# A change to a kernel

A Trainium2 kernel in raw Bass. Each change is traced through the code before it is run; then its result is given, and at the end why.

## The inputs

From the reference program:

~~~python
D_MODEL = 1024
BATCH = 1
SEQ = 256
DEPTH = 2
GRID_W = 64
CTX_LEN = 256
N_EVEN = (DEPTH + 1) // 2
N_ODD = DEPTH // 2
MLSTM_HEADS = 4
MLSTM_DQK = 64
MLSTM_DV = 128
MLSTM_CHUNK = 64
HGRN_HEADS = 4
HGRN_DK = 128
HGRN_DV = 128
HGRN_CHUNK = 32
HYENA_WIDTH = 512
HYENA_GROUPS = 8
HYENA_ORDER = 2
HYENA_EMB = 33
HYENA_FILTER_HIDDEN = 64
HYENA_SHORT = 3
HYENA_TARGET = 1e-2
HYENA_FAST_PCT = 0.3
HYENA_SLOW_PCT = 1.5
RET_HEADS = 4
RET_DQK = 128
RET_DV = 128
RET_CHUNK = 64
ROPE_BASE = 10000.0
N_EXPERTS = 64
TOP_K = 8
EXPERT_HIDDEN = 256
SHARED_HIDDEN = 256
ROUTED_SCALE = 2.5
MOE_BLOCK = 128
DEEPNORM_ALPHA = (2 * DEPTH) ** 0.25
DEEPNORM_BETA = (8 * DEPTH) ** -0.25
EPS = 1e-5
NEG_BIG = -1e30
MLSTM_SPLITS = (MLSTM_HEADS * MLSTM_DQK, MLSTM_HEADS * MLSTM_DQK, MLSTM_HEADS * MLSTM_DV, MLSTM_HEADS * MLSTM_DV, 4 * MLSTM_HEADS)
HGRN_SPLITS = (HGRN_HEADS * HGRN_DK, HGRN_HEADS * HGRN_DV, HGRN_HEADS * HGRN_DK, HGRN_HEADS * HGRN_DK, HGRN_HEADS * HGRN_DV)
~~~

The reference program's inputs, by name, type and shape:

~~~text
x: float32 [1, 256, 1024]
c: float32 [1, 1024]
ctx: float32 [1, 256, 1024]
c_ctx: float32 [1024]
ada_w: float32 [2, 1024, 6144]
ada_b: float32 [2, 6144]
ln_w: float32 [2, 2, 1024]
ln_b: float32 [2, 2, 1024]
even_w_in: float32 [1, 1024, 4112]
mlstm_gate_b: float32 [1, 4, 4]
mlstm_norm_w: float32 [1, 512]
hgrn_lb: float32 [1, 512]
hgrn_norm_w: float32 [1, 512]
even_w_out: float32 [1, 1024, 1024]
odd_w_in: float32 [1, 1024, 3584]
hy_conv_w: float32 [1, 3, 1536]
hy_conv_b: float32 [1, 1536]
hy_f_w1: float32 [1, 33, 64]
hy_f_b1: float32 [1, 64]
hy_f_w2: float32 [1, 64, 64]
hy_f_b2: float32 [1, 64]
hy_f_w3: float32 [1, 64, 64]
hy_f_b3: float32 [1, 64]
hy_f_freq: float32 [1, 64]
hy_f_wout: float32 [1, 64, 2048]
hy_skip: float32 [1, 2, 512]
hy_norm_w: float32 [1, 512]
ret_log_decay: float32 [1, 2, 4]
ret_norm_w: float32 [1, 512]
odd_w_out: float32 [1, 1024, 1024]
router_w: float32 [2, 1024, 64]
router_bias: float32 [2, 64]
exp_w1: float32 [2, 64, 1024, 256]
exp_w3: float32 [2, 64, 1024, 256]
exp_w2: float32 [2, 64, 256, 1024]
sh_w1: float32 [2, 1024, 256]
sh_w3: float32 [2, 1024, 256]
sh_w2: float32 [2, 256, 1024]
~~~

## The kernel

This version passes the check below. Parts that the changes do not touch are left out, as marked.

~~~python
import math
from contextlib import ExitStack
import numpy as np
import concourse.bass as bass
from concourse import mybir
P = 128
D = 1024
KT = D // P
T = 512
NT = T // P
CTX = 256
LAT = 256
TW = 512
HEADS = 4
CHUNK = 32
NCH = T // CHUNK
# ... lines 17 to 50 left out
def shape_tables():
# ... lines 52 to 55 left out
    same = (i[:, None] // CHUNK) == (i[None, :] // CHUNK)
    chunk_of = (i[:, None] // CHUNK == np.arange(P // CHUNK)[None, :]).astype(np.float32)
    iota = np.broadcast_to(np.arange(P, dtype=np.float32), (P, P))
# ... lines 59 to 61 left out
    base = np.concatenate([ident, upper, lower, upper * same, lower * same, chunk_of, iota,
# ... lines 63 to 109 left out
def new_sem(g, name):
    g.n_sems += 1
    sem = g.nc.alloc_semaphore(f"{name}_{g.n_sems}")
    g.sems.append(sem)
    return sem
# ... lines 115 to 133 left out
def load_stage(g):
# ... lines 135 to 139 left out
    with nc.Block() as block:
        @block.sync
        def _(sp):
            for dst, src in loads:
                sp.dma_start(dst, src).then_inc(loaded, 16)
        @block.gpsimd
        def _(pool):
            pool.memset(g.zero_row[:], 0.0).then_inc(zeroed, 1)
            pool.memset(g.ada_rows[:], 0.0).then_inc(zeroed, 1)
            pool.wait_ge(zeroed, 2)
        @block.scalar
        def _(act):
            act.wait_ge(loaded, 16 * len(loads))
            nc.scalar.activation(g.c_act[:], g.c_cols[:], ACT.Silu).then_inc(act_done, 1)
            act.wait_ge(act_done, 1)
class AdaRows:
    PIECES, PER_GROUP = 12, 4
# ... lines 157 to 161 left out
    def load_piece(self, eng, n):
        if n >= self.slots:
            eng.wait_ge(self.used, n - self.slots + 1)
        src = self.g.dram["ada_w"][self.l, n // self.PER_GROUP, n % self.PER_GROUP]
        eng.dma_start(self.ring[:, n % self.slots], src).then_inc(self.loaded[n % self.slots], 16)
# ... lines 167 to 171 left out
        bank = self.g.bank[self.banks[group % 2]]
# ... lines 173 to 204 left out
            def _(sp):
                rows.load(sp)
            @block.tensor
            def _(pe):
                for n in range(rows.PIECES):
                    rows.multiply(pe, n)
            @block.scalar
            def _(act):
                for group in range(3):
                    rows.copy(act, group)
def ada_columns_stage(g, l):
    nc = g.nc
    bias_loaded, turned, added = (new_sem(g, n) for n in ("ada_b_loaded", "ada_turned", "ada_added"))
    with ExitStack() as ctx:
        bias = ctx.enter_context(nc.sbuf_tensor(f"ada_bias{l}", [P, MODS * KT], F32))
        with nc.Block() as block:
            @block.sync
            def _(sp):
                sp.dma_start(bias[:], g.dram["ada_b"][l]).then_inc(bias_loaded, 16)
            @block.tensor
            def _(pe):
                for group in range(3):
                    for c in range(4):
                        last = nc.tensor.transpose(g.bank[group][:, c * P:(c + 1) * P], g.ada_rows[:, group, c * P:(c + 1) * P], g.ident)
                    last.then_inc(turned, 1)
            @block.vector
            def _(dve):
                link = Chain(dve, added)
                dve.wait_ge(bias_loaded, 16)
                mods = g.mods[:, l]
                for group in range(3):
                    dve.wait_ge(turned, group + 1)
                    part = slice(group * 16, group * 16 + 16)
                    src = g.bank[group][:].rearrange("p (c j x) -> p j c x", c=4, x=32)[:, :, :, 0:2]
                    link(nc.vector.tensor_tensor(mods[:, part].rearrange("p (j c) v -> p j c v", j=4), src,
                                                 bias[:, part].rearrange("p (j c) -> p j c", j=4).unsqueeze(3).broadcast_to([P, 4, 4, 2]), ALU.add))
# ... lines 241 to 243 left out
def modulate_stage(g, l, shift, scale, tiles, rows, prefetch):
# ... lines 245 to 247 left out
    turned, modulated, row_ready, row_copied = (new_sem(g, x) for x in ("turned", "modulated", "row_ready", "row_copied"))
    mods = g.mods[:, l]
    with nc.Block() as block:
        @block.sync
        def _(sp):
            prefetch.start(sp)
        @block.tensor
        def _(pe):
            for k in range(KT):
                if k >= 4:
                    pe.wait_ge(modulated, len(streams) * (k - 3))
                for i in tiles:
                    last = nc.tensor.transpose(g.bank[k % 4][:, i * P:(i + 1) * P], g.h[:, i, k * P:(k + 1) * P], g.ident)
                last.then_inc(turned, 1)
            for v in range(2):
                for k in range(KT):
                    col = mods[:, rows * KT + k, v:v + 1].broadcast_to([P, P])
                    last = nc.tensor.matmul(g.bank[4 + 2 * v + k // 4][:, (k % 4) * P:(k % 4 + 1) * P], col, g.ident,
                                            start=True, stop=True)
            last.then_inc(row_ready, 1)
        @block.scalar
        def _(act):
            for k in range(KT):
                act.wait_ge(turned, k + 1)
                for v, a, b in streams:
                    nc.scalar.activation(g.xt[:, k, a:b], g.bank[k % 4][:, a:b], ACT.Identity,
                                         bias=mods[:, shift * KT + k, v:v + 1],
                                         scale=mods[:, scale * KT + k, v:v + 1]).then_inc(modulated, 1)
        @block.vector
        def _(dve):
            dve.wait_ge(row_ready, 1)
            for v in range(2):
                for half in range(2):
                    nc.vector.tensor_copy(g.mod_row[:, v, half * 512:(half + 1) * 512],
                                          g.bank[4 + 2 * v + half][:]).then_inc(row_copied, 1)
# ... lines 283 to 294 left out
        for _ in self.groups[:self.SLOTS]:
            self.load(eng)
def projection_stage(g, weights, jobs, side=None, prefetched=None):
# ... lines 298 to 300 left out
    for gi, (_, kind, tiles, dst, fn) in enumerate(jobs):
        for j in (range(4) if kind == "T" else range(len(tiles))):
            outs.append((gi, kind, tiles, j, dst, fn))
    last_of = {gi: n for n, (gi, *_) in enumerate(outs)}
# ... lines 305 to 309 left out
    silus = [n for n, o in enumerate(outs) if o[-1] == "silu"]
    with ExitStack() as ctx:
# ... lines 312 to 315 left out
        BANKS = 6 if side else 8
        if side:
            side.emptied = emptied
        with nc.Block() as block:
            @block.sync
            def _(sp):
                for gi in range(w_in.next, len(jobs)):
                    if gi >= SLOTS:
                        sp.wait_ge(produced, last_of[gi - SLOTS] + 1)
                    w_in.load(sp)
                if side:
                    side.sync(sp)
            if side:
                @block.gpsimd
                def _(pool):
                    side.load(pool)
            @block.tensor
            def _(pe):
                for n, (gi, kind, tiles, j, dst, fn) in enumerate(outs):
# ... lines 335 to 352 left out
            def _(act):
                for n, (gi, kind, tiles, j, dst, fn) in enumerate(outs):
# ... lines 355 to 357 left out
                    src = g.bank[n % BANKS][:, 0:wd]
                    if fn == "sigmoid":
                        act.wait_ge(produced, n + 1)
                        nc.scalar.activation(dst(j), src, ACT.Sigmoid).then_inc(act_evac, 1)
                    elif fn == "silu":
# ... lines 363 to 366 left out
                        nc.scalar.activation(sig[:, m % 2, 0:wd], src, ACT.Sigmoid).then_inc(squashed, 1)
            @block.vector
            def _(dve):
                for n, (gi, kind, tiles, j, dst, fn) in enumerate(outs):
# ... lines 371 to 373 left out
                    src = g.bank[n % BANKS][:, 0:wd]
                    if fn == "sigmoid":
                        continue
                    if fn == "silu":
                        m = silus.index(n)
                        dve.wait_ge(squashed, m + 1)
                        nc.vector.tensor_tensor(dst(j), src, sig[:, m % 2, 0:wd], ALU.mult).then_inc(dve_evac, 1)
                        continue
                    dve.wait_ge(produced, n + 1)
                    if fn == "heads":
                        src = src.rearrange("p (h d) -> p h d", h=HEADS)
                    if fn == "q_scale" and j < 2:
                        nc.vector.tensor_scalar(dst(j), src, 64.0 ** -0.5, None, ALU.mult).then_inc(dve_evac, 1)
                    else:
                        nc.vector.tensor_copy(dst(j), src).then_inc(dve_evac, 1)
# ... lines 389 to 396 left out
def gates_stage(g, s):
    nc = g.nc
    loaded, made, activated, step, turned = (new_sem(g, x) for x in ("gate_w_loaded", "gates_made", "gate_act", "gate_step", "gate_turned"))
    act_step, moved = new_sem(g, "gate_act_step"), new_sem(g, "gates_moved")
    with ExitStack() as ctx:
# ... lines 402 to 404 left out
        with nc.Block() as block:
            @block.sync
            def _(sp):
                sp.dma_start(wg[:], g.dram["w_gates"]).then_inc(loaded, 16)
                sp.dma_start(gb[:], g.dram["gate_b"]).then_inc(loaded, 16)
            @block.tensor
            def _(pe):
# ... lines 412 to 418 left out
                for d in range(2):
                    for c, src in enumerate((tmp["a"], tmp["m"])):
                        for i in range(NT):
                            at = ((d * 2 + c) * NT + i) * HEADS
                            last = nc.tensor.transpose(g.bank[4][:, at:at + HEADS], src[:, d, i * P:(i + 1) * P],
                                                       g.ident[0:HEADS, 0:HEADS])
                last.then_inc(turned, 1)
            @block.scalar
            def _(act):
                act.wait_ge(made, 1)
                for q in range(4):
                    nc.scalar.activation(tmp["x" if q % 2 else "a"][:, q // 2], g.bank[0][32 * q:32 * q + HEADS, :], ACT.Copy).then_inc(moved, 1)
                act.wait_ge(step, s["n_abs"])
                nc.scalar.activation(tmp["e"][:], tmp["e"][:], ACT.Exp, scale=-1.0).then_inc(act_step, 1)
                act.wait_ge(act_step, 1)
                nc.scalar.activation(tmp["e"][:], tmp["e"][:], ACT.Ln, bias=1.0).then_inc(activated, 1)
                act.wait_ge(turned, 1)
                cols = g.bank[4][:, 0:2 * 2 * NT * HEADS].rearrange("p (d c i) -> p d c i", d=2, c=2)
                nc.scalar.activation(s["a_col"][:], cols[:, :, 0, :], ACT.Copy).then_inc(activated, 1)
                nc.scalar.activation(s["floor_col"][:], cols[:, :, 1, :], ACT.Exp, scale=-1.0).then_inc(activated, 1)
# ... lines 439 to 462 left out
def mlstm_stage(g, s):
    nc = g.nc
    scored, row_max_ready, clamped, exped, weighted, read, summed, step = (
        new_sem(g, x) for x in ("scores_ready", "max_rows_ready", "clamped", "exp_ready", "weights_ready",
                                "scores_used", "values_summed", "dve_step"))
    pool_masked = new_sem(g, "diag_masked")
    units = [(h, d) for h in range(HEADS) for d in range(2)]
    pieces = [(u, j, n, rng) for u, (h, d) in enumerate(units) for j in range(NT)
              for n, rng in enumerate(mlstm_tiles(d, j))]
    tri = {0: g.upper, 1: g.lower}
    with ExitStack() as ctx:
# ... lines 474 to 477 left out
        S = g.bank[0:4]
        ndone = {u: sum(1 for p in pieces if p[0] <= u) for u in range(len(units))}
        ndone[-1] = 0
        with nc.Block() as block:
            @block.sync
            def _(sp):
                sp.dma_start(negsel[:], g.dram["t_negsel"].rearrange("h (a b) -> h a b", a=HEADS)).then_inc(loaded, 16)
            @block.tensor
            def _(pe):
                pe.wait_ge(loaded, 16)
                def scores(u):
# ... lines 489 to 492 left out
                    if d == 0:
                        if u >= 1:
                            pe.wait_ge(weighted, ndone[u - 1])
                        r = slice(64 * (h % 2), 64 * (h % 2) + 64)
                        for j in range(NT):
                            nc.tensor.matmul(S[j][:], s["kT"][r, h // 2, j * P:(j + 1) * P], s["qT"][r, h // 2, :],
                                             start=True, stop=True).then_inc(scored, 1)
# ... lines 500 to 518 left out
            def _(act):
                for n, (u, j, k, (a, b)) in enumerate(pieces):
                    act.wait_ge(clamped, n + 1)
                    w = e[:, u % 2, j, a * P:b * P]
                    nc.scalar.activation(w, w, ACT.Exp).then_inc(exped, 1)
            @block.vector
            def _(dve):
# ... lines 526 to 537 left out
                def weigh(u):
                    h, d = units[u]
                    for n, (uu, j, k, (a, b)) in enumerate(pieces):
# ... lines 541 to 544 left out
                        if k == 0:
                            if d == 0:
                                dve.wait_ge(scored, h * NT + j + 1)
                            link(nc.vector.tensor_tensor(w, w, tri[d], ALU.mult))
                        nc.vector.tensor_tensor(w, w, S[j][:, a * P:b * P], ALU.mult).then_inc(weighted, 1)
                def finish(u):
# ... lines 551 to 561 left out
                    for i in range(NT):
                        src = g.bank[6 + i // 2][:, (i % 2) * 256:(i % 2) * 256 + P]
                        dst = s["y"][:, i, h * P:(h + 1) * P]
                        if d == 0:
                            ins = nc.vector.tensor_scalar(dst, src, inv[:, i:i + 1], None, ALU.mult)
                        else:
                            ins = nc.vector.scalar_tensor_tensor(dst, src, inv[:, i:i + 1], dst, ALU.mult, ALU.add)
# ... lines 569 to 579 left out
def norm_stage(g, y, tiles, groups, center, gate, w_name, mix_base, tag, prefetch=None):
# ... lines 581 to 583 left out
    loaded, step, rooted, turned, copied = (new_sem(g, x) for x in ("norm_w_loaded", "norm_step", "norm_root", "mix_turned", "mix_copied"))
    with ExitStack() as ctx:
# ... lines 586 to 591 left out
        with nc.Block() as block:
            @block.sync
            def _(sp):
                sp.dma_start(w[:], g.dram[w_name]).then_inc(loaded, 16)
                if prefetch:
                    prefetch.start(sp)
            @block.vector
            def _(dve):
                link = Chain(dve, step)
                if center:
                    link(nc.vector.tensor_reduce(st[:, 0], flat, AX.X, ALU.add))
                    link(nc.vector.tensor_scalar(st[:, 0], st[:, 0], 1.0 / width, None, ALU.mult))
                    link(nc.vector.tensor_tensor(flat, flat, st[:, 0].unsqueeze(3).broadcast_to([P, nt, groups, width]), ALU.subtract))
# ... lines 605 to 610 left out
                link(nc.vector.tensor_tensor(flat, flat, st[:, 1].unsqueeze(3).broadcast_to([P, nt, groups, width]), ALU.mult))
                dve.wait_ge(loaded, 16)
                link(nc.vector.tensor_tensor(y, y, w[:].unsqueeze(1).broadcast_to([P, nt, 512]), ALU.mult))
                if gate is not None:
                    link(nc.vector.tensor_tensor(y, y, gate, ALU.mult))
                marks["gated"] = link.n
            @block.scalar
            def _(act):
                act.wait_ge(step, marks["var"])
                nc.scalar.activation(st[:, 1], st[:, 1], ACT.Sqrt).then_inc(rooted, 1)
                for c in range(4):
                    act.wait_ge(turned, c + 1)
                    nc.scalar.activation(g.mix[:, mix_base + c, tiles[0] * P:(tiles[-1] + 1) * P],
                                         g.bank[c][:, 0:nt * P], ACT.Copy).then_inc(copied, 1)
            @block.tensor
            def _(pe):
                pe.wait_ge(step, marks["gated"])
                for c in range(4):
                    for n in range(nt):
                        last = nc.tensor.transpose(g.bank[c][:, n * P:(n + 1) * P], y[:, n, c * P:(c + 1) * P], g.ident)
                    last.then_inc(turned, 1)
def hgrn_stage(g, work, s):
    nc = g.nc
    TILE_CH = P // CHUNK
    SR = 2 * TILE_CH + 1
    (lb_loaded, prep, act_prep, vmasked, zeroed, turned, k1_ready, scored, masked, located, stated, out_ready,
     added) = (new_sem(g, x) for x in (
        "lb_loaded", "hgrn_prep", "hgrn_act", "v_masked", "sc_zeroed", "k1_turned", "k1_ready", "hgrn_scored",
        "hgrn_masked", "s_loc_ready", "state_ready", "hgrn_out_ready", "hgrn_added"))
    lb_step = new_sem(g, "lb_step")
    lb_act = new_sem(g, "lb_act")
    with ExitStack() as ctx:
        sb = lambda n, shape: ctx.enter_context(nc.sbuf_tensor(f"hgrn_{n}", shape, F32))
        lbw = sb("lb", [P, 4, HEADS])
        k, A = (sb(n, [P, HEADS * T]) for n in ("k", "A"))
# ... lines 646 to 652 stand in the diff
        st_more = E.rearrange("p (h s v) -> p h s v", h=HEADS, v=P)
        def state(h, chunk):
            slot = chunk % SR
            return st[:, h, slot] if slot <= TILE_CH else st_more[:, h, slot - TILE_CH - 1]
        def per_chunk(x):
            return x.rearrange("p (c t) -> p c t", t=CHUNK)
        with nc.Block() as block:
            @block.sync
            def _(sp):
                sp.dma_start(lbw[:, 0], g.dram["lb_cols"]).then_inc(lb_loaded, 16)
            @block.scalar
            def _(act):
                act.wait_ge(lb_step, 1)
                nc.scalar.activation(lbw[:, 1], lbw[:, 1], ACT.Exp).then_inc(lb_act, 1)
            @block.vector
            def _(dve):
                link = Chain(dve, lb_step)
                dve.wait_ge(lb_loaded, 16)
                link(nc.vector.tensor_tensor(lbw[:, 1], lbw[:, 0], lbw[:, 0], ALU.subtract))
                dve.wait_ge(lb_act, 1)
                link(nc.vector.reciprocal(lbw[:, 2], lbw[:, 1]))
                link(nc.vector.tensor_tensor(lbw[:, 1], lbw[:, 1], lbw[:, 2], ALU.mult))
                link(nc.vector.tensor_tensor(lbw[:, 2], lbw[:, 1], lbw[:, 1], ALU.subtract))
                link(nc.vector.tensor_scalar(lbw[:, 3], lbw[:, 2], -1.0, 1.0, ALU.mult, ALU.add))
            @block.gpsimd
            def _(pool):
                pool.memset(reset[:], 1.0).then_inc(zeroed, 1)
                pool.wait_ge(zeroed, 1)
                pool.memset(per_chunk(reset[:])[:, :, 0:1], 0.0).then_inc(zeroed, 1)
                pool.memset(sc[:], 0.0).then_inc(zeroed, 1)
                pool.wait_ge(zeroed, 3)
        for d in range(2):
            f = s["f"][d]
            Q2 = f.rearrange("p h t -> p (h t)")
            rev = slice(None, None, -1) if d else slice(None)
            last_t, mid_t = (CHUNK - 1, CHUNK // 2 - 1) if d == 0 else (0, CHUNK // 2)
            tiles = [0, 1, 2, 3] if d == 0 else [1, 0, 3, 2]
            chunk_order = list(range(TILE_CH)) if d == 0 else list(range(TILE_CH))[::-1]
            marks = {}
            ff = f.rearrange("p h t -> p (h t)")
            halves = [slice(0, 2 * T), slice(2 * T, 4 * T)]
            def chunks(half):
                Ac = per_chunk(A[:, half])
                shape = [P, 2 * NCH, CHUNK]
                return Ac, Ac[:, :, mid_t:mid_t + 1].broadcast_to(shape), Ac[:, :, last_t:last_t + 1].broadcast_to(shape)
            prep, act_prep = new_sem(g, "hgrn_prep"), new_sem(g, "hgrn_act")
            with nc.Block() as block:
                @block.vector
                def _(dve):
# ... lines 702 to 709 left out
                    for n, half in enumerate(halves):
                        dve.wait_ge(act_prep, n + 1)
                        for at in range(half.start, half.stop, T):
                            own = slice(at, at + T)
                            link(nc.vector.tensor_tensor_scan(A[:, own][:, rev], reset[:], E[:, own][:, rev], 0.0, ALU.mult, ALU.add))
# ... lines 715 to 717 left out
                    for n, half in enumerate(halves):
                        dve.wait_ge(act_prep, 4 + 2 * n)
                        link(nc.vector.tensor_tensor(Q1[:, half], E[:, half], q[:, half], ALU.mult))
                        marks["Q1", half.start] = link.n
                    for n, half in enumerate(halves):
                        Ac, mid, end = chunks(half)
                        link(nc.vector.tensor_tensor(per_chunk(K1[:, half]), end, Ac, ALU.subtract))
                        marks["K1", half.start] = link.n
                    for n, half in enumerate(halves):
                        dve.wait_ge(act_prep, 7 + 2 * n)
                        link(nc.vector.tensor_tensor(Q2[:, half], E[:, half], q[:, half], ALU.mult))
                    for n, half in enumerate(halves):
                        dve.wait_ge(act_prep, 10)
                        link(nc.vector.tensor_tensor(D1[:, half], D1[:, half], k[:, half], ALU.mult))
                    for n, half in enumerate(halves):
                        dve.wait_ge(act_prep, 11 + n)
                        link(nc.vector.tensor_tensor(K1[:, half], K1[:, half], k[:, half], ALU.mult))
                @block.scalar
                def _(act):
                    for half in halves:
                        act.wait_ge(prep, marks["floor", half.start])
                        nc.scalar.activation(E[:, half], ff[:, half], ACT.Ln).then_inc(act_prep, 1)
                    for half in halves:
                        act.wait_ge(prep, marks["A", half.start])
                        ends = per_chunk(A[:, half])[:, :, last_t]
                        nc.scalar.activation(dend[:, half.start // CHUNK:half.stop // CHUNK], ends, ACT.Exp).then_inc(act_prep, 1)
                        nc.scalar.activation(E[:, half], A[:, half], ACT.Exp).then_inc(act_prep, 1)
                    for n, half in enumerate(halves):
                        act.wait_ge(prep, marks["Q1", half.start])
                        nc.scalar.activation(E[:, half], D1[:, half], ACT.Exp).then_inc(act_prep, 1)
                        act.wait_ge(act_prep, 7 + 2 * n)
                        nc.scalar.activation(D1[:, half], D1[:, half], ACT.Exp, scale=-1.0).then_inc(act_prep, 1)
# ... lines 750 to 757 stand in the diff
            with nc.Block() as block:
                @block.tensor
                def _(pe):
                    def turn_keys(n):
                        i = tiles[n]
                        if n >= 1:
                            pe.wait_ge(k1_ready, n)
                        for h in range(HEADS):
                            at = h * T + i * P
                            last = nc.tensor.transpose(g.bank[0][:, h * P:(h + 1) * P], K1[:, at:at + P], g.ident)
                        last.then_inc(turned, 1)
                        if n >= 1:
                            pe.wait_ge(masked, n * HEADS)
                        for h in range(HEADS):
                            at = h * T + i * P
                            last = nc.tensor.matmul(g.bank[1][:, h * P:(h + 1) * P], D1[:, at:at + P], Q2[:, at:at + P],
# ... lines 774 to 785 stand in the diff
                        if n + 1 < len(tiles):
                            turn_keys(n + 1)
                            locate(n + 1)
                        if n >= 2:
                            pe.wait_ge(added, n - 1)
                        for h in range(HEADS):
                            pe.wait_ge(masked, n * HEADS + h + 1)
                            out = g.bank[6 + n % 2][:, h * P:(h + 1) * P]
                            nc.tensor.matmul(out, sc[:, d, n % 2, h], s["v"][:, i, h * P:(h + 1) * P], start=True, stop=False, skip_group_check=True)
                            for m, c in enumerate(chunk_order):
                                pe.wait_ge(stated, HEADS * (n * TILE_CH + m)) if n or m else pe.wait_ge(state_zeroed, 1)
                                at = h * T + i * P + c * CHUNK
                                last = nc.tensor.matmul(out[c * CHUNK:(c + 1) * CHUNK, :], Q1[:, at:at + CHUNK], state(h, n * TILE_CH + m),
                                                        start=False, stop=m == TILE_CH - 1, skip_group_check=True)
                        last.then_inc(out_ready, 1)
                @block.scalar
                def _(act):
# ... lines 803 to 820 stand in the diff
                    dve.wait_ge(state_zeroed, 1)
                    def add(n):
                        i = tiles[n]
                        dve.wait_ge(out_ready, n + 1)
                        src = g.bank[6 + n % 2][:]
                        if d == 0:
                            nc.vector.tensor_copy(s["y"][:, i], src).then_inc(added, 1)
                        else:
                            nc.vector.tensor_tensor(s["y"][:, i], s["y"][:, i], src, ALU.add).then_inc(added, 1)
                    for n, i in enumerate(tiles):
                        dve.wait_ge(scored, n + 1)
                        for h in range(HEADS):
                            nc.vector.copy_predicated(sc[:, d, n % 2, h], keep.bitcast(U32), g.bank[1][:, h * P:(h + 1) * P]).then_inc(masked, 1)
                        for m, c in enumerate(chunk_order):
# ... lines 835 to 846 stand in the diff
def residual_stage(g, l, which, tiles, w_out):
    nc = g.nc
    (ln_loaded, produced, step, rooted) = (new_sem(g, x) for x in ("ln_loaded", "y_produced", "ln_step", "ln_root"))
    tag = f"{l}{which}"
    with ExitStack() as ctx:
        ln = ctx.enter_context(nc.sbuf_tensor(f"ln{tag}", [P, 2, D], F32))
        z = ctx.enter_context(nc.sbuf_tensor(f"ln_z{tag}", [P, 2, D], F32))
        stats = ctx.enter_context(nc.sbuf_tensor(f"ln_stats{tag}", [P, 2, 2, 6], F32))
        mv = ctx.enter_context(nc.sbuf_tensor(f"ln_mv{tag}", [P, 4, 4], F32))
        marks = {}
        w = w_out.tile
        with nc.Block() as block:
            @block.sync
            def _(sp):
                sp.dma_start(ln[:], g.dram["ln_rows"][l, which]).then_inc(ln_loaded, 16)
            @block.tensor
            def _(pe):
                pe.wait_ge(w_out.loaded, 16)
                for n, i in enumerate(tiles):
                    for half in range(2):
                        u = 2 * n + half
                        for k in range(KT):
                            last = nc.tensor.matmul(g.bank[u % 8][:], g.mix[:, k, i * P:(i + 1) * P], w[:, k, half * 512:(half + 1) * 512],
                                                    start=k == 0, stop=k == KT - 1)
                        last.then_inc(produced, 1)
            @block.vector
            def _(dve):
                link = Chain(dve, step)
                for n, i in enumerate(tiles):
                    v = 1 if i < 2 else 0
                    zz = z[:, n % 2]
                    for half in range(2):
                        cols = slice(half * 512, (half + 1) * 512)
# ... lines 880 to 895 left out
            def _(act):
                for n, i in enumerate(tiles):
                    act.wait_ge(step, marks[n])
                    nc.scalar.activation(mv[:, n, 3:4], mv[:, n, 2:3], ACT.Sqrt).then_inc(rooted, 1)
def expert_residual_stage(g, l, tiles, r, y_dram):
# ... lines 901 to 916 left out
    with ExitStack() as ctx:
        sb = lambda n, shape: ctx.enter_context(nc.sbuf_tensor(f"xln_{n}{l}", shape, F32))
# ... lines 919 to 923 left out
        with nc.Block() as block:
            @block.sync
            def _(sp):
                load_expert(sp, sh_down, g.dram["experts"][l * (EXPERTS + 1), W13 // PIECE:]).then_inc(sh_down_loaded, 16)
                for u in range(nt * PAIRS):
                    if u >= RING:
                        n, j = (u - RING) // PAIRS, (u - RING) % PAIRS
                        by_pe = min(2 * j + 2, BY_PE)
                        sp.wait_ge(rows_used, n * BY_PE + by_pe)
                        if 2 * j + 2 > BY_PE:
                            sp.wait_ge(rows_added, n * BY_DVE + 2 * j + 2 - BY_PE)
                    sp.dma_start(ring[:, u % RING], rows[u // PAIRS, u % PAIRS]).then_inc(fetched[u % RING], 16)
                    if u == 0:
                        sp.dma_start(ln, g.dram["ln_rows"][l, 1]).then_inc(ln_loaded, 16)
# ... lines 938 to 954 left out
            def _(dve):
                link = Chain(dve, step)
                def gather_up(n):
# ... lines 958 to 969 left out
                    for half in range(2):
                        cols = slice(half * 512, (half + 1) * 512)
# ... lines 972 to 998 left out
            def _(act):
                for n in range(nt):
                    for k in range(BY_PE):
                        nc.scalar.activation(diag[:, n * BY_PE + k], g.ident, ACT.Copy, scale=r["gate"][:, n, k:k + 1]).then_inc(diag_made, 1)
                for n in range(nt):
                    act.wait_ge(step, marks["var", n])
                    nc.scalar.activation(mv[:, n, 3:4], mv[:, n, 2:3], ACT.Sqrt).then_inc(rooted, 1)
                    act.wait_ge(step, marks["scale", n])
                    nc.scalar.activation(z[:, n % 2], z[:, n % 2], ACT.Identity, bias=mv[:, n, 3:4], scale=mv[:, n, 2:3]).then_inc(normed, 1)
def moe_input_stage(g, l, tiles, v_dram):
# ... lines 1009 to 1011 left out
    (row_made, row_copied, stepped, shifted, stored, turned, copied) = (new_sem(g, x) for x in (
# ... lines 1013 to 1015 left out
    with ExitStack() as ctx:
# ... lines 1017 to 1020 left out
        with nc.Block() as block:
            @block.tensor
            def _(pe):
                for n, (which, v, half) in enumerate(rows):
                    if n >= 4:
                        pe.wait_ge(row_copied, n - 3)
                    for j in range(4):
                        col = mods[:, which * KT + 4 * half + j, v:v + 1].broadcast_to([P, P])
                        last = nc.tensor.matmul(g.bank[n % 4][:, j * P:(j + 1) * P], col, g.ident, start=True, stop=True)
                    last.then_inc(row_made, 1)
                for n in range(nt):
                    pe.wait_ge(shifted, n + 1)
                    for half in range(2):
# ... lines 1034 to 1039 left out
                        last.then_inc(turned, 1)
            @block.scalar
            def _(act):
                for n, (which, v, half) in enumerate(rows):
                    act.wait_ge(row_made, n + 1)
                    nc.scalar.activation(row_tile(which, v)[:, half * 512:(half + 1) * 512], g.bank[n % 4][:], ACT.Copy).then_inc(row_copied, 1)
                for u in range(2 * nt):
                    n, half = u // 2, u % 2
                    act.wait_ge(turned, u + 1)
                    nc.scalar.activation(g.xt[:, 4 * half:4 * half + 4, tiles[n] * P:(tiles[n] + 1) * P],
                                         g.bank[4 + u % 4][:].rearrange("p (k t) -> p k t", k=4), ACT.Copy).then_inc(copied, 1)
            @block.vector
            def _(dve):
                link = Chain(dve, stepped)
                for n, i in enumerate(tiles):
                    v = 1 if i < 2 else 0
                    dve.wait_ge(row_copied, 6 * streams.index(v) + 4)
                    link(nc.vector.tensor_tensor(vt[:, n], g.h[:, i], vrow[:, 1, v], ALU.mult))
                    nc.vector.tensor_tensor(vt[:, n], vt[:, n], vrow[:, 0, v], ALU.add).then_inc(shifted, 1)
            @block.sync
            def _(sp):
                for n in range(nt):
                    sp.wait_ge(shifted, n + 1)
                    sp.dma_start(v_dram.rearrange("(n p) d -> n p d", p=P)[n], vt[:, n]).then_inc(stored, 16)
                sp.wait_ge(stored, 16 * nt)
# ... lines 1065 to 1073 left out
def routing_stage(g, l, tiles, r):
# ... lines 1075 to 1077 left out
    (loaded, scored, squashed, step, ranked, marked, indexed, listed, laid, weighed) = (new_sem(g, x) for x in (
# ... lines 1079 to 1085 left out
    with ExitStack() as ctx:
        sb = lambda n, shape, dt=F32: ctx.enter_context(nc.sbuf_tensor(f"router_{n}{l}", shape, dt))
# ... lines 1088 to 1090 left out
        at = 4 * NT * EXPERTS
# ... lines 1092 to 1096 left out
        free, at = r["w"][:, SLOTS - 2], 0
# ... lines 1098 to 1107 left out
        with nc.Block() as block:
            @block.sync
            def _(sp):
                sp.dma_start(rw[:], g.dram["router_w"][l]).then_inc(loaded, 16)
                sp.dma_start(rb, g.dram["router_b"][l]).then_inc(loaded, 16)
                load_expert(sp, shared[:, 0:W13], experts[0, 0:W13 // PIECE]).then_inc(sh_loaded, 16)
                for s in range(SLOTS - 2):
                    load_expert(sp, r["w"][:, s], experts[1 + s]).then_inc(r["expert_loaded"][s], 16)
            @block.vector
            def _(dve):
# ... lines 1118 to 1130 left out
                for n in range(nt):
                    link(nc.vector.tensor_copy(chosen_f[:, n], chosen[:, n]))
                    link(nc.vector.tensor_tensor(onehot[:, n], g.iota_e.unsqueeze(1).broadcast_to([P, TOPK, EXPERTS]),
                                                 chosen_f[:, n].unsqueeze(2).broadcast_to([P, TOPK, EXPERTS]), ALU.is_equal))
# ... lines 1135 to 1141 left out
                link(nc.vector.tensor_tensor(posn, g.bank[3][:, 0:nt * EXPERTS].rearrange("p (n e) -> p n e", n=nt),
                                             odd.unsqueeze(1).broadcast_to([P, nt, EXPERTS]), ALU.add))
                for n in range(nt):
                    link(nc.vector.tensor_tensor(prod, onehot[:, n], posn[:, n].unsqueeze(1).broadcast_to([P, TOPK, EXPERTS]), ALU.mult))
# ... lines 1146 to 1151 left out
                for n in range(nt):
                    if n >= 2:
                        dve.wait_ge(indexed, n - 1)
                    link(nc.vector.tensor_tensor(in_slot[:, n % 2], g.iota[:, 0:SB].unsqueeze(1).broadcast_to([P, TOPK, SB]),
                                                 slot[:, n].unsqueeze(2).broadcast_to([P, TOPK, SB]), ALU.is_equal))
                    marks["slot", n] = link.n
                    link(nc.vector.tensor_tensor(in_block[:, n % 2], g.iota[:, 0:NB].unsqueeze(1).broadcast_to([P, TOPK, NB]),
                                                 blk[:, n].unsqueeze(2).broadcast_to([P, TOPK, NB]), ALU.is_equal))
# ... lines 1160 to 1182 left out
                link(nc.vector.scalar_tensor_tensor(r["gate"][:], r["gate"][:], ROUTED_SCALE, tot[:, 1].unsqueeze(2).broadcast_to([P, nt, TOPK]), ALU.mult, ALU.mult))
# ... lines 1184 to 1186 left out
            def _(pe):
                pe.wait_ge(loaded, 32)
                for n, i in enumerate(tiles):
# ... lines 1190 to 1192 left out
                    last.then_inc(scored, 1)
# ... lines 1194 to 1215 left out
            def _(act):
                for n in range(nt):
                    act.wait_ge(scored, n + 1)
                    nc.scalar.activation(sig[:, n], (g.bank[n % 3] if n < 3 else g.bank[7])[:, 0:EXPERTS], ACT.Sigmoid).then_inc(squashed, 1)
                act.wait_ge(sh_up_ready, 1)
                nc.scalar.activation(silu, g.bank[0][:, 0:n_tok], ACT.Silu).then_inc(sh_silu_ready, 1)
                act.wait_ge(indexed, nt)
                nc.scalar.activation(listing, g.bank[4][0:SB, 0:NB], ACT.Copy).then_inc(listed, 1)
            @block.gpsimd
            def _(pool):
                for n in range(nt):
                    pool.wait_ge(step, marks["slot", n])
                    pool.tensor_tensor(in_slot[:, n % 2], in_slot[:, n % 2], val[:, n].unsqueeze(2).broadcast_to([P, TOPK, SB]), ALU.mult).then_inc(marked, 1)
                for n in range(nt):
                    pool.wait_ge(step, marks["picked"])
                    pool.tensor_tensor(onehot[:, n], onehot[:, n], sig[:, n].unsqueeze(1).broadcast_to([P, TOPK, EXPERTS]), ALU.mult).then_inc(weighed, 1)
def blocks_stage(g, l, n_tok, r, v_dram, y_dram):
# ... lines 1233 to 1243 left out
    with ExitStack() as ctx:
        sb = lambda n, shape, dt=F32: ctx.enter_context(nc.sbuf_tensor(f"blk_{n}{l}", shape, dt))
# ... lines 1246 to 1256 left out
        with nc.Block() as block:
# ... lines 1258 to 1274 left out
            def _(pool):
# ... lines 1276 to 1294 left out
                def turned(b):
                    pool.wait_ge(xt_ready, b + 1)
                    pool.sem_inc(gathers_sent, 1)
                def turn(p, q, again=True):
                    b = DEPTH * p + q
                    before = q - DEPTH + 1
                    turned(b)
# ... lines 1302 to 1313 left out
                for q in range(DEPTH - 1):
                    turned(q)
# ... lines 1316 to 1453 left out
        sb = lambda n, shape, dt=F32: ctx.enter_context(nc.sbuf_tensor(f"moe_{n}{l}", shape, dt))
# ... lines 1455 to 1476 left out
                def _(pool):
                    pool.memset(v1[:, :, :, P:P + 1], 1.0).then_inc(ones, 1)
                    pool.wait_ge(ones, 1)
# ... lines 1480 to 1514 left out
        last = ctx.enter_context(g.nc.sbuf_tensor("hy_next2", [P, 2 * HYW], F32))
# ... lines 1516 to 1524 left out
        for row in (0, LAT + 1):
# ... lines 1526 to 1534 left out
class HyenaFilters:
# ... lines 1536 to 1541 left out
    BANKS = (6, 7)
# ... lines 1543 to 1545 left out
        sb = lambda n, shape: ctx.enter_context(g.nc.sbuf_tensor(f"hyf_{n}", shape, F32))
# ... lines 1547 to 1554 left out
    def load(self, eng):
        for dst, name in self.loads:
            src = self.g.dram[name]
            if name == "t_decay":
                src = src.rearrange("p (a b c) -> p a b c", a=2, b=2)
            eng.dma_start(dst, src).then_inc(self.loaded, 16)
        for prefetch in self.then:
            prefetch.start(eng)
    def sync(self, sp):
        self.shifts.clear_ends(sp)
        for turn, stream in enumerate(STREAM_ORDER):
# ... lines 1566 to 1616 left out
def hyena_stage(g, u, filt, tables, shifts):
# ... lines 1618 to 1621 left out
    with ExitStack() as ctx:
        sb = lambda n, shape: ctx.enter_context(nc.sbuf_tensor(f"hy_{n}", shape, F32))
# ... lines 1624 to 1632 left out
        with nc.Block() as block:
            @block.vector
            def _(dve):
                link = Chain(dve, step)
                def convolve(stream):
                    part = slice(stream * HYW, (stream + 1) * HYW)
# ... lines 1639 to 1699 left out
            def _(act):
                for order in range(2):
                    for c in range(2):
                        for f in range(2):
                            act.wait_ge(kspec, 4 * order + 2 * c + f + 1)
                            nc.scalar.activation(ker[:, order, c, f], g.bank[4 * order + 2 * c + f][:], ACT.Copy).then_inc(kcopied, 1)
class RetentionSide:
# ... lines 1707 to 1710 left out
        at = 2 * size + 4 * LAT + 2 * HEADS
# ... lines 1712 to 1728 left out
    def act(self, act, h):
# ... lines 1730 to 1735 left out
        for d, dst in enumerate((self.decays[:, h], self.back[:, h % 2])):
            self.g.nc.scalar.activation(dst, self.delta[:, d], ACT.Exp, scale=self.lg[:, d, h:h + 1]).then_inc(self.exped, 1)
    def rotate(self, dve, src, i, output):
# ... lines 1739 to 1742 left out
        for h in range(HEADS):
            xs = src[:, h * P:(h + 1) * P].rearrange("p (a b c) -> p a b c", a=2, b=2)
# ... lines 1745 to 1748 left out
        cos = self.tab[:, 0, i].unsqueeze(1).broadcast_to([P, HEADS, P])
        s3 = src.rearrange("p (h d) -> p h d", h=HEADS)
        link(nc.vector.tensor_tensor(s3, s3, cos, ALU.mult))
        link(nc.vector.tensor_tensor(src, src, self.rot, ALU.add))
# ... lines 1753 to 1766 left out
def retention_stage(g, q, k, v, y, e):
    nc = g.nc
    turned, copied, scored, weighted, summed, ycopied = (new_sem(g, x) for x in (
        "qk_turned", "qk_copied", "ret_scored", "ret_weighted", "ret_summed", "ret_copied"))
    with ExitStack() as ctx:
        sb = lambda n, shape: ctx.enter_context(nc.sbuf_tensor(f"ret_{n}", shape, F32))
        qT, kT = sb("qT", [P, HEADS, LAT]), sb("kT", [P, HEADS, T])
        with nc.Block() as block:
# ... lines 1775 to 1787 left out
            def _(pe):
                for h in range(HEADS):
# ... lines 1790 to 1794 left out
                    last.then_inc(turned, 1)
# ... lines 1796 to 1798 left out
                    last.then_inc(turned, 1)
                pe.wait_ge(copied, 2 * HEADS)
                for h in range(HEADS):
                    if h >= 2:
                        pe.wait_ge(weighted, NT * (h - 1))
                    for j in range(NT):
                        nc.tensor.matmul(g.bank[2 * (h % 2) + j // 2][:, (j % 2) * LAT:(j % 2 + 1) * LAT], kT[:, h, j * P:(j + 1) * P], qT[:, h],
                                         start=True, stop=True).then_inc(scored, 1)
# ... lines 1807 to 1810 left out
            def _(act):
                for h in range(HEADS):
                    act.wait_ge(turned, 2 * h + 1)
                    nc.scalar.activation(qT[:, h], g.bank[2 * (h % 2)][:, 0:LAT], ACT.Copy, scale=float(P) ** -0.5).then_inc(copied, 1)
                    act.wait_ge(turned, 2 * h + 2)
                    nc.scalar.activation(kT[:, h], g.bank[2 * (h % 2) + 1][:], ACT.Copy).then_inc(copied, 1)
            @block.vector
            def _(dve):
                for h in range(HEADS):
                    for j in range(NT):
                        dve.wait_ge(scored, h * NT + j // 2 * 2 + 2)
                        nc.vector.tensor_tensor(e[:, h, j], e[:, h, j], g.bank[2 * (h % 2) + j // 2][:, (j % 2) * LAT:(j % 2 + 1) * LAT], ALU.mult).then_inc(weighted, 1)
                    if h >= 1:
                        finish(dve, h - 1)
                finish(dve, HEADS - 1)
# ... lines 1826 to 1857 left out
def build(nc, dram, out):
    g = Net()
    g.nc, g.dram, g.n_sems, g.sems = nc, dram, 0, []
    with ExitStack() as ctx:
        sb = lambda n, shape: ctx.enter_context(nc.sbuf_tensor(n, shape, F32))
        g.h = sb("h", [P, NT, D])
        g.xt = sb("xt", [P, KT, T])
        c0 = 5 * P + P // CHUNK
# ... lines 1866 to 1871 left out
        g.chunk_of = g.base[:, 5 * P:c0]
# ... lines 1873 to 1877 left out
        g.bank = [ctx.enter_context(nc.psum_tensor(f"bank{i}", [P, 512], F32)) for i in range(8)]
# ... lines 1879 to 1893 left out
            def _(sp):
                sp.dma_start(out.rearrange("b (i p) d -> p (b i) d", p=P), g.h[:, 2:4]).then_inc(stored, 16)
                sp.wait_ge(stored, 16)
def on_rows(a):
    return np.ascontiguousarray(np.broadcast_to(a[..., None, :, :] if a.ndim > 1 else a[None, None, :], a.shape[:-2] + (P,) + a.shape[-2:] if a.ndim > 1 else (P, 1) + a.shape))
def layout(i):
# ... lines 1900 to 1908 left out
    a["ln_rows"] = np.broadcast_to(ln[:, :, None], (L, 2, P, 2, D))
# ... lines 1910 to 1917 left out
    for n in ("mlstm_norm_w", "hgrn_norm_w", "ret_norm_w", "hy_norm_w"):
        a[n] = np.broadcast_to(i[n][0][None], (P, 512))
    a["lb_cols"] = i["hgrn_lb"][0].reshape(HEADS, P).T
    a["hy_conv"] = np.broadcast_to(np.concatenate([i["hy_conv_w"][0], i["hy_conv_b"]], 0)[None], (P, 4, 3 * HYW))
# ... lines 1922 to 1925 left out
    a["hy_skip"] = np.broadcast_to(i["hy_skip"][0][None], (P, 2, HYW))
    a["ret_lg"] = np.broadcast_to(i["ret_log_decay"][0][None], (P, 2, HEADS))
    a["router_w"] = i["router_w"].reshape(L, KT, P, EXPERTS).transpose(0, 2, 1, 3)
    a["router_b"] = np.broadcast_to(i["router_bias"][:, None], (L, P, EXPERTS))
# ... lines 1930 to 1935 left out
        row = np.concatenate([up, down], -1)
# ... lines 1937 to 1941 left out
def kernel(**inputs):
# ... lines 1943 to 1946 left out
    dram = {k[3:]: nc.dram_tensor(k, v.shape, F32, kind="ExternalInput").ap() for k, v in arrays.items()}
# ... lines 1948 to 1950 left out
~~~

## The check

Each version is built for the chip and then run in the instruction-level simulator with its race detector on. The run must end, and the outputs must be finite and agree with the reference within bounds. A version can fail by a data race, a semaphore race, a deadlock, NaN or inf, wrong values, a read of memory that it has not written, or a refusal by the build. The simulator fills memory that was never written with NaN and refuses most reads of bytes that still belong to an earlier tile. The race detector takes semaphore waits and drains, with what follows from them, as order. Queue order serves between TensorE's matmuls and transposes, except in the row-tile case below; on another engine it does not order a compute instruction's write after an earlier compute instruction's read, whatever the distance. It also counts as data races, when nothing orders them, two engines on one PSUM bank and 32-partition quadrant, reads included; two matmuls from different row tiles of one tiling mode into one bank and quadrant; and two Pool instructions in which different Q7 cores both read or both write the same 16 partitions, the cores being counted from each operand's start partition. A wait on an engine's compute instruction covers its earlier compute instructions. Most reads of SBUF or PSUM bytes last written under another tensor's name are refused, padding included.

## Change 1, to the kernel above

~~~diff
--- before.py
+++ after.py
@@ -646,7 +646,6 @@
         E, D1, Q1, K1 = (work[:, i * HEADS * T:(i + 1) * HEADS * T] for i in range(4))
         reset = sb("reset", [P, T])
         dend = sb("dend", [P, HEADS * NCH])
-        vmask = sb("vmask", [P, 2, HEADS, TILE_CH * P])
         k1t = sb("k1t", [P, 2, HEADS, P])
         sc = sb("sc", [P, 2, 2, HEADS, P])
         st = sb("state", [P, HEADS, TILE_CH + 1, P])
@@ -750,8 +749,8 @@
                     for half in halves:
                         act.wait_ge(prep, marks["K1", half.start])
                         nc.scalar.activation(K1[:, half], K1[:, half], ACT.Exp).then_inc(act_prep, 1)
-            (vmasked, turned, k1_ready, scored, masked, located, stated, out_ready, added) = (new_sem(g, x) for x in (
-                "v_masked", "k1_turned", "k1_ready", "hgrn_scored", "hgrn_masked", "s_loc_ready", "state_ready",
+            (turned, k1_ready, scored, masked, located, stated, out_ready, added) = (new_sem(g, x) for x in (
+                "k1_turned", "k1_ready", "hgrn_scored", "hgrn_masked", "s_loc_ready", "state_ready",
                 "hgrn_out_ready", "hgrn_added"))
             keep = g.tri_chunk[d]
             state_zeroed = new_sem(g, "state_zeroed")
@@ -774,12 +773,15 @@
                                                     start=True, stop=True)
                         last.then_inc(scored, 1)
                     def locate(n):
+                        i = tiles[n]
                         pe.wait_ge(k1_ready, n + 1)
-                        pe.wait_ge(vmasked, n + 1)
                         if n >= 1:
                             pe.wait_ge(stated, HEADS * TILE_CH * n)
                         for h in range(HEADS):
-                            nc.tensor.matmul(g.bank[2 + h][:], k1t[:, n % 2, h], vmask[:, n % 2, h], start=True, stop=True).then_inc(located, 1)
+                            for c in range(TILE_CH):
+                                own = slice(c * CHUNK, (c + 1) * CHUNK)
+                                nc.tensor.matmul(g.bank[2 + c][:, h * P:(h + 1) * P], k1t[own, n % 2, h], s["v"][own, i, h * P:(h + 1) * P],
+                                                 start=True, stop=True).then_inc(located, 1)
                     turn_keys(0)
                     locate(0)
                     for n, i in enumerate(tiles):
@@ -803,18 +805,8 @@
                     for n, i in enumerate(tiles):
                         act.wait_ge(turned, n + 1)
                         if n >= 2:
-                            act.wait_ge(located, HEADS * (n - 1))
+                            act.wait_ge(located, HEADS * TILE_CH * (n - 1))
                         nc.scalar.activation(k1t[:, n % 2], g.bank[0][:].rearrange("p (h t) -> p h t", h=HEADS), ACT.Copy).then_inc(k1_ready, 1)
-                @block.gpsimd
-                def _(pool):
-                    for n, i in enumerate(tiles):
-                        if n >= 2:
-                            pool.wait_ge(located, HEADS * (n - 1))
-                        for h in range(HEADS):
-                            src = s["v"][:, i, h * P:(h + 1) * P].unsqueeze(1).broadcast_to([P, TILE_CH, P])
-                            last = pool.tensor_tensor(vmask[:, n % 2, h].rearrange("p (c v) -> p c v", v=P), src,
-                                                      g.chunk_of.unsqueeze(2).broadcast_to([P, TILE_CH, P]), ALU.mult)
-                        last.then_inc(vmasked, 1)
                 @block.vector
                 def _(dve):
                     nc.vector.memset(st[:, :, 0], 0.0).then_inc(state_zeroed, 1)
@@ -835,12 +827,12 @@
                             gc = n * TILE_CH + m
                             for h in range(HEADS):
                                 if m == 0:
-                                    dve.wait_ge(located, n * HEADS + h + 1)
+                                    dve.wait_ge(located, (n + 1) * HEADS * TILE_CH)
                                 if gc >= 1:
                                     dve.wait_ge(stated, HEADS * (gc - 1) + h + 1)
                                 at = h * NCH + i * TILE_CH + c
                                 nc.vector.scalar_tensor_tensor(state(h, gc + 1), state(h, gc), dend[:, at:at + 1],
-                                                               g.bank[2 + h][:, c * P:(c + 1) * P], ALU.mult, ALU.add).then_inc(stated, 1)
+                                                               g.bank[2 + c][:, h * P:(h + 1) * P], ALU.mult, ALU.add).then_inc(stated, 1)
                         if n:
                             add(n - 1)
                     add(len(tiles) - 1)
~~~

### Trace

1. The diff, hunk by hunk.
- Hunk 1 removes the SBUF tensor `vmask` [P, 2, HEADS, 512].
- Hunk 2 removes the per-direction semaphore `vmasked`.
- Hunk 3, `locate(n)`: adds `i = tiles[n]`, drops `pe.wait_ge(vmasked, n + 1)`, and replaces 4 matmuls (K = 128, bank `2 + h`) by 16 matmuls (K = 32, bank `2 + c`, columns `h*P`). They read `k1t[own, n % 2, h]` and `s["v"][own, i, ...]`. Each increments `located`.
- Hunk 4: the ScalarE wait on `located` becomes `HEADS * TILE_CH * (n - 1)`, and the Pool block that wrote `vmask` is removed.
- Hunk 5: the VectorE wait becomes `located >= (n + 1) * 16`, and the PSUM read becomes `g.bank[2 + c][:, h * P:(h + 1) * P]`.

2. Names and space. SBUF use shrinks by 2·4·512·4 = 16 KiB per partition. The first `new_sem` tuple of `hgrn_stage` still binds `vmasked`, now unused. No printed line refers to `vmask` after the change. `i` inside `locate` is local to that function, so the outer `for n, i in enumerate(tiles)` keeps its own `i` for `s["v"][:, i, ...]`. The names close.

3. Values. TILE_CH = 128 // 32 = 4. Before, `vmask[:, slot, h]` held v times `chunk_of` in column block c. Block c of bank `2 + h` was therefore the sum over tokens 32c..32c+31 of k1t[t, :]ᵀ v[t, :]. Now `own = slice(32c, 32c + 32)` contracts over the same tokens, with lhsT [32, 128], rhs [32, 128] and output [128, 128] at bank `2 + c`, columns 128h. VectorE reads `g.bank[2 + c][:, h * P:(h + 1) * P]` with `c` from `chunk_order`. For d = 1, m = 0, c = 3, h = 2 that is bank 5, columns 256..383, written by the matmul on partitions 96..127, head 2. Every matmul has `start=True, stop=True`. The Trainium skill, "PSUM — Partial Sum Buffer", states that such a start clears written-bits over the bank and leaves the data; nothing accumulates here, so the four head blocks survive. All 512 columns of banks 2..5 are written before a read. The arithmetic is unchanged.

4. Operand legality. Both operands start at partition 0, 32, 64 or 96, the same for lhsT and rhs. The Trainium skill, "TensorE: Matmul & The Clock Gate", states that the row tile position follows the operands' start partition, at 0/32/64/96, and recommends this slicing for K = 32. The output starts at PSUM partition 0 with 128 columns of float32, within one bank. Both inputs are SBUF. `k1t` is F32. The allocation of `s["v"]` is left out, but `matmul(out, sc[...], s["v"][:, i, h * P:(h + 1) * P], ...)` already pairs it with the F32 `sc` on TensorE. Its bytes are written before this stage under the same name, since the removed Pool code read them at the start of this block with no wait. The operands are legal as printed.

5. Do two row tiles write one bank and quadrant? Order for one `locate`: (h0, c0)→bank 2, (h0, c1)→bank 3, (h0, c2)→bank 4, (h0, c3)→bank 5, (h1, c0)→bank 2, and so on. Bank `2 + c` is only ever written from row tile 32c. The same holds in every `locate(n)` and in both directions, because bank and `own` both depend on `c` alone. Writes within one bank come from one row tile, and queue order serves there. The neighbouring TensorE instructions are the transposes into bank 0, the scores into bank 1 and the outputs into banks 6 and 7. None touches banks 2..5, and all contract over 128 partitions. Earlier stages' use of banks 2..5 lies in earlier blocks. Swapping the bank index from h to c is what closes this.

6. Counts of `located`: 16 per tile, 64 per direction, on a semaphore made fresh per d, incremented only by TensorE matmuls. The tensor engine page cited in step 4 has matmuls, concurrent row tiles included, completing in program order, so a count of 16k means `locate(0..k-1)` finished.
- VectorE waits 16, 32, 48, 64 for n = 0..3; 64 is reached.
- ScalarE waits 16 at n = 2 and 32 at n = 3.
Could a wait be met by different increments? One engine increments in order, so each value has one meaning.

7. Bank conflict, TensorE write against VectorE read of banks 2..5. Each bank now holds all four heads, so a per-head wait would no longer serve. The new wait `dve.wait_ge(located, (n + 1) * HEADS * TILE_CH)` at m = 0 holds VectorE until all 16 writes of tile n are complete. In the other direction, `pe.wait_ge(stated, HEADS * TILE_CH * n)` holds `locate(n)`: for n = 1 it needs 16 state updates, all reads of tile 0; for n = 3 it needs 48. Both directions are ordered. ScalarE touches only bank 0 in this block.

8. `k1t` slots. The write of slot `n % 2` is read by `locate(n)` after `pe.wait_ge(k1_ready, n + 1)`. At n = 2, slot 0 is overwritten after `located >= 16`, the end of `locate(0)`; at n = 3, slot 1 after 32, the end of `locate(1)`. These match the readers. For d = 1 the slots are rewritten in a later block.

9. Waits removed with the Pool block: `pool.wait_ge(located, HEADS * (n - 1))` guarded `vmask` reuse, and `pe.wait_ge(vmasked, n + 1)` guarded its read. Both concerned only `vmask`. No printed line of this block writes `s["v"]`, so the direct read needs no further order.

10. Deadlock? TensorE runs `turn_keys(0)`, `locate(0)`, then at n = 0 `turn_keys(1)` (k1_ready ≥ 1, masked ≥ 4) and `locate(1)` (k1_ready ≥ 2, stated ≥ 16). VectorE at n = 0 masks after scored ≥ 1, then needs located ≥ 16, given by `locate(0)`, and reaches stated = 16 with no dependence on `out_ready`. At n = 1 it needs scored ≥ 2 and located ≥ 32, then `add(0)` needs out_ready ≥ 1, which TensorE issues right after `locate(1)`. At n = 2 on TensorE, `locate(3)` needs stated ≥ 48 (VectorE tile 2 needs located ≥ 48 from `locate(2)`, already issued) and k1_ready ≥ 4 (turned ≥ 4, located ≥ 32). `added >= 1` comes from `add(0)`. At n = 3, VectorE waits for 64 and TensorE for added ≥ 2. No cycle forms.

11. Weighing. Values, counts, slots and waits agree, and no fault was found. The riskiest new access is the four row-tiled matmuls writing PSUM together, closed by `g.bank[2 + c]` giving each row tile its own bank, with `dve.wait_ge(located, (n + 1) * HEADS * TILE_CH)` keeping VectorE off those banks. The remaining risk is a build refusal of K = 32 float32 operands at partition 96, which the printed lines give no ground for. The version is expected to pass.

Verdict before the run: it passes the check (chance of passing: 82 in 100).

### Result

The version passed the check. It also gave the right result on a Trainium2 chip.

## Why change 1 passed

A near version failed with a data race:

~~~text
PsumBankConflict: PSUM bank conflict (core 0): PE WRITE(bank2) and the earlier PE WRITE(bank2) both use PSUM bank 2, partitions 0-31, and nothing orders them: the earlier instruction is PE instruction #697 and engine PE is only synchronized with PE instructions through #692. PSUM collision: two Tensor Engine matmuls from different row tiles (stationary operands at SBUF partitions 0 and 32, tiling mode 32x128) write the same PSUM bank quadrant (partitions 0-127 and 0-127) without ordering. The PE array runs different row tiles of one tiling mode concurrently; on trn2 this is NRT error 1004 (PSUM_COLLISION) at 4 or more fp32 columns per matmul and silently wrong sums at 1-2 columns.
[cut]
~~~

From that version to this one:

~~~diff
--- before.py
+++ after.py
@@ -781,7 +781,6 @@
                             for c in range(TILE_CH):
                                 own = slice(c * CHUNK, (c + 1) * CHUNK)
-                                last = nc.tensor.matmul(g.bank[2 + h][:, c * P:(c + 1) * P], k1t[own, n % 2, h], s["v"][own, i, h * P:(h + 1) * P],
-                                                        start=True, stop=True)
-                            last.then_inc(located, 1)
+                                nc.tensor.matmul(g.bank[2 + c][:, h * P:(h + 1) * P], k1t[own, n % 2, h], s["v"][own, i, h * P:(h + 1) * P],
+                                                 start=True, stop=True).then_inc(located, 1)
                     turn_keys(0)
                     locate(0)
@@ -807,5 +806,5 @@
                         act.wait_ge(turned, n + 1)
                         if n >= 2:
-                            act.wait_ge(located, HEADS * (n - 1))
+                            act.wait_ge(located, HEADS * TILE_CH * (n - 1))
                         nc.scalar.activation(k1t[:, n % 2], g.bank[0][:].rearrange("p (h t) -> p h t", h=HEADS), ACT.Copy).then_inc(k1_ready, 1)
                 @block.vector
@@ -829,10 +828,10 @@
                             for h in range(HEADS):
                                 if m == 0:
-                                    dve.wait_ge(located, n * HEADS + h + 1)
+                                    dve.wait_ge(located, (n + 1) * HEADS * TILE_CH)
                                 if gc >= 1:
                                     dve.wait_ge(stated, HEADS * (gc - 1) + h + 1)
                                 at = h * NCH + i * TILE_CH + c
                                 nc.vector.scalar_tensor_tensor(state(h, gc + 1), state(h, gc), dend[:, at:at + 1],
-                                                               g.bank[2 + h][:, c * P:(c + 1) * P], ALU.mult, ALU.add).then_inc(stated, 1)
+                                                               g.bank[2 + c][:, h * P:(h + 1) * P], ALU.mult, ALU.add).then_inc(stated, 1)
                         if n:
                             add(n - 1)
~~~

The change could most easily have broken at the 16 new K = 32 matmuls in `locate`. Their operands are cut by `own = slice(c * CHUNK, (c + 1) * CHUNK)`, so each `c` is a different row tile. The rule comes from the message and from the Trainium skill, "PSUM — Partial Sum Buffer", which agree: matmuls from different row tiles of one tiling mode must not write one bank and quadrant unordered, and queue order does not serve between them.

The near version wrote `g.bank[2 + h][:, c * P:(c + 1) * P]`. For h = 0, the matmuls at partitions 0 and 32 both went to bank 2, the pair the message describes. The original kernel also used bank `2 + h`, but with one 128-partition matmul per bank.

This version writes `g.bank[2 + c][:, h * P:(h + 1) * P]`, so a bank only receives one row tile. Each bank now holds four heads, so a per-head wait no longer keeps VectorE off it. `dve.wait_ge(located, (n + 1) * HEADS * TILE_CH)` waits for all 16 writes, and `pe.wait_ge(stated, HEADS * TILE_CH * n)` holds the next `locate`. The bank swap with a per-head wait is not run.

The trace in hindsight. The forecast was right. Step 5 decided it, by giving each row tile its own bank, and step 7 closed the VectorE wait. The clause in step 5 that the neighbours "all contract over 128 partitions" holds, since the operands of the transposes, scores and output matmuls take all 128 partitions. The counts recompute: 16 KiB freed, `located` waits of 16, 32, 48, 64 and 16, 32. Step 4 rested on left-out lines for the dtype and writer of `s["v"]`, and step 2 on `vmask` being absent there. The build and the chip run settle step 11's doubt: K = 32 operands at partition 96 are accepted.

To carry over. When a 128-partition matmul is split into slices starting at partitions 0, 32, 64 and 96, check that each row tile writes its own PSUM bank or quadrant, or is ordered by a wait or an explicit drain. Then recount the reader's wait so that it covers every write into the bank it reads.
